# Modulated transformer blocks with retention, attention, convolution and gated feed-forward layers

A Trainium2 kernel in raw Bass, and a series of changes to it. Each change is traced through the code, then its result is given.

The kernel streams weight chunks into two `raw` slots; ScalarE copies each chunk to `WH` in float32r, VectorE writes the remainder to `WL`, and TensorE multiplies with `mm3`, which takes the high-high, high-low and low-high products. Activations are split the same way, for example by `norm_hi` on ScalarE and `norm_lo` on VectorE, which work through a four-slot `tmp` buffer. Matmul results go to eight PSUM banks that ScalarE and VectorE read. Order between engines, and in many places between instructions of one engine, is made by explicit counting semaphores: `hi_done` and `lo_done` count chunks, `mm_done` counts 16 per chunk, and `bank_free` counts banks given back.

## The inputs

The reference program's inputs, by name, type and shape:

~~~text
x: float32 [1, 512, 1024]
c: float32 [1, 1024]
ctx: float32 [1, 256, 1024]
c_ctx: float32 [1024]
w_ada: float32 [1, 1024, 6144]
b_ada: float32 [1, 6144]
g_mix_pre: float32 [1, 1024]
g_mix_post: float32 [1, 1024]
g_ffn_pre: float32 [1, 1024]
g_ffn_post: float32 [1, 1024]
w_in: float32 [1, 1024, 2560]
ret_decay_fwd: float32 [1, 4]
ret_decay_bwd: float32 [1, 4]
w_out: float32 [1, 1024, 1024]
w_up: float32 [1, 1024, 5632]
conv_w: float32 [1, 3, 5632]
conv_b: float32 [1, 5632]
w_down: float32 [1, 2816, 1024]
c_2: float32 [1, 1024]
ada_w_2: float32 [1, 1024, 6144]
ada_b_2: float32 [1, 6144]
pre_mix_g_2: float32 [1, 1024]
post_mix_g_2: float32 [1, 1024]
pre_ffn_g_2: float32 [1, 1024]
post_ffn_g_2: float32 [1, 1024]
w_in_2: float32 [1, 1024, 4608]
conv_w_2: float32 [1, 31, 512]
conv_b_2: float32 [1, 512]
conv_ln_g_2: float32 [1, 512]
conv_ln_b_2: float32 [1, 512]
w_conv_out_2: float32 [1, 512, 1024]
w_att_out_2: float32 [1, 512, 1024]
w_o_2: float32 [1, 1024, 1024]
w_ffn_in_2: float32 [1, 1024, 5632]
w_ffn_out_2: float32 [1, 2816, 1024]
~~~

## The kernel

This version passes the check below. Parts that the changes do not touch are left out, as marked.

~~~python
from contextlib import ExitStack
import numpy as np
import concourse.bass as bass
from concourse import mybir
P = 128
D, L, LC = 1024, 512, 256
KT = D // P
TT, TC = L // P, LC // P
HEADS, HD = 4, 128
RET = HEADS * HD
GROUPS = 4
FF = ((8 * D // 3 + 127) // 128) * 128
FT = FF // P
ROW = 64
NH2, HD2 = 8, 64
CW = 512
CT = CW // P
TAPS = 31
EPS = 1e-6
CH = 2048
NEG = -1e30
C_KV, C_Q, C_F, C_DFT, C_G = 0, 4, 6, 8, 10
C_OUT = 12
C_UP = 16
C_DOWN = C_UP + FT
C_U = C_DOWN + 12
C_K2, C_V2, C_Q2, C_GATES = C_U + 4, C_U + 6, C_U + 8, C_U + 10
C_MERGE = C_GATES + 8
C_O = C_MERGE + 4
C_UP2 = C_O + 4
C_DOWN2 = C_UP2 + FT
N_CHUNKS = C_DOWN2 + 12
ADA_FIRST = 8
ADA_LATER = 40
JOBS_UP = 14
JOBS_DOWN = JOBS_UP + FT // 2
VECS = [("c", KT), ("cc", KT), ("c2", KT), ("b_ada", 48), ("b_ada2", 48), ("g0", KT), ("p0", KT), ("g1", KT),
        ("p1", KT), ("g2", KT), ("p2", KT), ("g3", KT), ("p3", KT), ("cw", 3 * 2 * FT), ("cb", 2 * FT),
        ("cw2", TAPS * CT), ("cb2", CT), ("lng", CT), ("lnb", CT), ("dec", 2 * HEADS), ("mpos", 2 * TC)]
VAT = {}
# ... lines 41 to 44 left out
NV = _at
B_OUT, B_UP = 0, KT
B_DOWN = B_UP + 2 * FT
B_U = B_DOWN + KT
B_K2, B_V2, B_Q2, B_MERGE = B_U + 8, B_U + 12, B_U + 16, B_U + 20
B_O = B_MERGE + 16
B_UP2 = B_O + KT
B_DOWN2 = B_UP2 + 2 * FT
SHIFT_AT, SCALE_AT, GATE_AT = {1: 8, 2: 32, 3: 56}, {1: 16, 2: 40, 3: 64}, {0: 0, 1: 24, 2: 48, 3: 72}
Z_BANKS = (0, 1, 2, 3, 6, 7)
SP_AT = (0, P, 3 * P, 6 * P)
BAND = L + (TT - 1) * P
def build(nc, weights, ada, x_t, ctx_t, vecs, rope, band, pos, csd, masks, out):
    F, R = mybir.dt.float32, mybir.dt.float32r
    ALU, ACT = mybir.AluOpType, mybir.ActivationFunctionType
    mult, add, sub = ALU.mult, ALU.add, ALU.subtract
    stack = ExitStack()
    with stack:
        KB = 1024
        base = [(nc.sbuf_base + 31) // 32 * 32]
        def fix(name, shape, dt=F):
            size = int(np.prod(shape[1:])) * 4
            t = nc.alloc_sbuf_tensor_at(name, shape, dt, offset=base[0])
            base[0] += (size + 31) // 32 * 32
            return t
        def over(name, shape, at, dt=F):
            return nc.alloc_sbuf_tensor_at(name, shape, dt, offset=int(at))
# ... lines 72 to 75 left out
        WH, WL = fix("WH", [P, 2, CH], R), fix("WL", [P, 2, CH], R)
# ... lines 77 to 93 left out
        U = base[0]
# ... lines 95 to 125 left out
        GH, GL = over("GH", [P, FT, L], U, R), over("GL", [P, FT, L], U + 44 * KB, R)
# ... lines 127 to 146 left out
        bank = [stack.enter_context(nc.psum_tensor(f"bank{i}", [P, 512], F)) for i in range(8)]
        sems = {}
        class Sems:
            def __getattr__(self, name):
                if name not in sems:
                    sems[name] = stack.enter_context(nc.semaphore(name))
                return sems[name]
        s = Sems()
        adaf_in = [stack.enter_context(nc.semaphore(f"adaf{i}_in")) for i in range(ADA_FIRST)]
        raw_in = [stack.enter_context(nc.semaphore(f"raw{i}_in")) for i in range(2)]
        ada_in = [stack.enter_context(nc.semaphore(f"ada_half{i}_in")) for i in range(2)]
        def v(name, i, n=1):
            return vec[:, VAT[name] + i:VAT[name] + i + n]
        def step(n, of):
            return 1 if n < of - 1 else 17 - of
        def done(c, n, of):
            return 16 * c + (n + 1 if n < of - 1 else 16)
        def dft_done(g):
            return 16 * C_DFT + g + 1 if g < GROUPS - 1 else 16 * (C_DFT + 2)
        block = stack.enter_context(nc.Block())
        class Chain:
            def __init__(self, eng, sem):
                self.eng, self.sem, self.n, self.extra = eng, sem, 0, None
            def link(self, ins):
                self.n += 1
                ins.then_inc(self.sem, 1)
                self.eng.wait_ge(self.sem, self.n if self.extra is None else self.extra + self.n)
            def enter(self, i, per):
                self.extra, self.start, self.per = i * per, self.n, per
            def leave(self, passes):
                assert self.n - self.start == self.per, self.n - self.start
                self.n, self.extra = self.start + passes * self.per, None
# ... lines 179 to 198 left out
            def load_chunk(c, slot):
                sp.wait_ge(s.lo_done, c - 1)
                sp.dma_start(raw[:, slot, :], weights[c]).then_inc(raw_in[slot], 16)
            def load_half_job(a, j):
                sp.wait_ge(s.ada_read, 2 * a + (j - 1))
                sp.dma_start(ada_half[:, j, :], ada[a + ADA_FIRST, :, j * (CH // 2):(j + 1) * (CH // 2)])\
                    .then_inc(ada_in[j], 16)
            def load_job(a):
                for j in range(2):
                    load_half_job(a, j)
# ... lines 209 to 242 left out
        def _(pool):
            nc.gpsimd.memset(eps[:, :], EPS).then_inc(s.eps_ready, 1)
            nc.gpsimd.memset(ones[:, :], 1.0).then_inc(s.ones_ready, 1)
        @block.scalar
        def _(act):
            A = nc.scalar.activation
            own = Chain(act, s.act_own)
            def split_hi(c, slot, first=False):
                act.wait_ge(raw_in[slot], c * 8 + 16 - 8 * slot)
                if not first:
                    act.wait_ge(s.mm_done, 16 * c - 16)
                A(WH[:, slot, :], raw[:, slot, :], ACT.Copy).then_inc(s.hi_done, 1)
            def norm_hi(m, tmp, hi, width, mul_s, done_s, shift):
                for k in range(KT):
                    act.wait_ge(mul_s, m * KT + k + 1)
                    A(hi[:, k, :], tmp[:, k % 4, 0:width], ACT.Identity, bias=shift(k)).then_inc(done_s, 1)
            def inverse_root(to, mean_of, scale, ready):
                own.link(A(to, mean_of, ACT.Ln, bias=eps[:, :], scale=scale))
                A(to, to, ACT.Exp, scale=-0.5).then_inc(ready, 1)
            def pin_ln_exp():
                act.preload_act_table_set("natural_log_exp_and_others")
            act.wait_ge(s.vec_in, 16)
            A(csil[:, :, 0], v("c", 0, KT), ACT.Silu).then_inc(s.csil_ready, 1)
            A(csil[:, :, 1], v("cc", 0, KT), ACT.Silu).then_inc(s.csil_ready, 1)
            A(csil2[:, :], v("c2", 0, KT), ACT.Silu).then_inc(s.csil_ready, 1)
            pin_ln_exp()
            act.wait_ge(s.ctx_in, 16)
            for k in range(KT):
                if k >= 3:
                    act.wait_ge(s.csq_used, k - 2)
                A(scratch[:, k % 2, 0:LC] if k else csqacc[:, :], ctxT[:, k, :], ACT.Square).then_inc(s.csq_ready, 1)
            act.wait_ge(s.x_in, 32)
            for k in range(KT):
                if k == 1:
                    act.wait_ge(s.csq_used, KT - 1)
                if k >= 3:
                    act.wait_ge(s.xsq0_used, k - 2)
                A(scratch[:, k % 2, :] if k else sqacc[:, :], xT[:, k, :], ACT.Square).then_inc(s.xsq0_ready, 1)
            def squares_of_x(m):
                for k in range(KT):
                    act.wait_ge(s.x_new, (m - 1) * KT + k + 1)
                    if k < 2:
                        act.wait_ge(s.ystat_done, m)
                    else:
                        act.wait_ge(s.xsq_used, (m - 1) * KT + k - 1)
                    A(scratch[:, k % 2, :], xT[:, k, :], ACT.Square).then_inc(s.xsq_ready, 1)
            act.wait_ge(s.cstat_done, 1)
            act.wait_ge(s.eps_ready, 1)
            inverse_root(crstd[:, :], bank[6][:, 0:LC], 1.0 / D, s.croot_ready)
            act.wait_ge(s.lg_abs, 1)
            own.link(A(lg[:, 1, :], lg[:, 1, :], ACT.Exp))
            A(lg[:, 1, :], lg[:, 1, :], ACT.Ln, bias=1.0).then_inc(s.lg_ln, 1)
            act.wait_ge(s.lg_ready, 1)
            for d in range(2):
                for h in range(HEADS):
                    A(zeta[:, d, h, :], v("mpos", d * TC, TC), ACT.Exp,
                      scale=lg[:, 0, d * HEADS + h:d * HEADS + h + 1]).then_inc(s.zeta_exp, 1)
            act.wait_ge(s.xstat_done, 1)
            inverse_root(rstd[:, :], bank[5][:, :], 1.0 / D, s.xroot_ready)
            for q in range(4):
                act.wait_ge(s.mod0_sum, 2 * q + 2)
                A(m0row[:, 4 * P * q:4 * P * (q + 1)], bank[q][0:2, :], ACT.Copy).then_inc(s.mod0_row, 1)
                if q == 2:
                    act.wait_ge(s.csd_in, 16)
                    A(csdH[:, :], csd_in[:, :], ACT.Copy).then_inc(s.csd_hi, 1)
                    split_hi(0, 0, True)
            act.wait_ge(s.mod0_ready, 2)
            norm_hi(0, tmp0, hH, L, s.norm_mul, s.h_hi, lambda k: mod0[:, k, 0:1])
            norm_hi(0, tmp0, hcH, LC, s.cnorm_mul, s.hc_hi, lambda k: mod0[:, k, 1:2])
            act.wait_ge(s.hc_lo, KT)
            def rope_tile(i, tmp, pb, dst, head, done, swapped, summed, hi):
                act.wait_ge(s.mm_done, done)
                if i >= 2:
                    act.wait_ge(summed, i - 1)
                A(tmp[0:64, i % 2, :], pb[64:128, :], ACT.Copy)
                A(tmp[64:128, i % 2, :], pb[0:64, :], ACT.Copy).then_inc(swapped, 1)
                act.wait_ge(summed, i + 1)
                A(dst[:, head, :], tmp[:, 2 + i % 2, :], ACT.Copy).then_inc(hi, 1)
            def states_hi(p):
                act.wait_ge(s.state_done, p + 1)
                A(sH[:, :, 2 * p:2 * p + 2, :],
                  bank[3][:, :].rearrange("p (d h e) -> p d h e", d=2, h=2), ACT.Copy).then_inc(s.state_hi, 1)
            for p in range(2):
                split_hi(2 * p + 1, 1, p == 0)
# ... lines 327 to 330 left out
                for tt in range(TC):
                    act.wait_ge(s.kc_scaled, 2 * p + tt + 1)
                    if p:
                        act.wait_ge(s.state_done, p)
                    A(kcH[:, tt, :, :], kctmp[:, :, :], ACT.Copy).then_inc(s.kc_hi, 1)
                split_hi(2 * p + 2, 0)
                for n in range(2):
                    act.wait_ge(s.mm_done, done(2 * p + 1, n, 3))
                    A(vH[:, 2 * n:2 * n + 2, 256 * p:256 * p + 256],
                      bank[n][:, :].rearrange("p (t e) -> p t e", t=2), ACT.Copy).then_inc(s.v_hi, 1)
                act.wait_ge(s.mm_done, done(2 * p + 1, 2, 3))
                A(vcH[:, :, :], bank[2][:, :].rearrange("p (t e) -> p t e", t=2), ACT.Copy).then_inc(s.vc_hi, 1)
            for p in range(2):
                split_hi(C_Q + p + 1, 1 - p)
# ... lines 345 to 349 left out
            def decays(h):
                act.wait_ge(s.decay_arg, h + 1)
                A(decay[h % 2][:, :], decay[h % 2][:, :], ACT.Exp).then_inc(s.decay_ready, 1)
            def token_decays(h):
                if h:
                    act.wait_ge(s.cross_read, h)
                A(xi[:, 0, :], posT[:, :], ACT.Exp, scale=lg[:, 0, h:h + 1]).then_inc(s.xi_ready, 1)
                A(xi[:, 1, :], posT[:, :], ACT.Exp, scale=lg[:, 1, HEADS + h:HEADS + h + 1],
                  bias=lg[:, 2, HEADS + h:HEADS + h + 1]).then_inc(s.xi_ready, 1)
            def o_square(h):
                act.wait_ge(s.o_sum, h + 1)
                A(scratch[:, 1, :], oT[:, h, :], ACT.Square).then_inc(s.osq_ready, 1)
            def o_root(h):
                act.wait_ge(s.ostat_done, h + 1)
                if h:
                    act.wait_ge(s.o_norm, h)
                inverse_root(rstd[:, :], bank[1][:, :], 1.0 / HD, s.oroot_ready)
# ... lines 367 to 406 left out
            for p in range(2):
                split_hi(C_G + p + 1, 1 - p)
                for n in range(2):
                    i = 2 * p + n
                    act.wait_ge(s.mm_done, done(C_G + p, n, 2))
                    if i >= 2:
                        act.wait_ge(s.mix_lo, GROUPS + i - 1)
                    A(scratch[:, i % 2, :], bank[n][:, :], ACT.Silu).then_inc(s.g_silu, 1)
                    act.wait_ge(s.g_mul, i + 1)
                    A(mixH[:, i, :], scratch[:, i % 2, :], ACT.Copy).then_inc(s.mix_hi, 1)
            def out_squares(m, n, done_at):
                act.wait_ge(s.mm_done, done_at)
                if n >= 3:
                    act.wait_ge(s.ysq_used, 6 * m + n - 2)
                elif m == 0:
                    act.wait_ge(s.mix_lo, KT)
                elif m == 2:
                    act.wait_ge(s.mg_lo, KT)
                to = sqacc[:, :] if n == 0 else scratch[:, n % 2, :]
                A(to, bank[n % 4][:, :], ACT.Square).then_inc(s.ysq_ready, 1)
            def out_root(m):
                act.wait_ge(s.ystat_done, m + 1)
                inverse_root(rstd[:, :], bank[4][:, :], 1.0 / D, s.root_ready)
# ... lines 430 to 437 left out
                pin_ln_exp()
                for p in range(4):
                    for j in range(3):
                        if 3 * p + j != skip:
                            split_hi(c0 + 3 * p + j + 1, (3 * p + j + 1) % 2)
                    for n in range(2):
                        out_squares(m, 2 * p + n, done(c0 + 3 * p + 2, n, 2))
                out_root(m)
            def x_root(m):
                act.wait_ge(s.xsq_used, m * KT)
                if m:
                    act.wait_ge(s.x_new, m * KT)
                inverse_root(rstd[:, :], bank[5][:, :], 1.0 / D, s.xroot_ready)
            def next_norm(m):
                squares_of_x(m)
                x_root(m)
                act.wait_ge(s.gm_ready, m)
                at = SHIFT_AT[m]
                norm_hi(m, tmp1, hH, L, s.norm_mul, s.h_hi, lambda k: mod[:, at + k:at + k + 1])
# ... lines 457 to 460 left out
            with act.Fori(0, FT // 2) as i:
                for j in range(2):
                    for x, tmp in enumerate((tA, tB)):
# ... lines 464 to 466 left out
                        A(tmp[:, j, :], bank[2 * j + x][:, :], ACT.Identity, bias=vec[:, bass.ds(2 * i + b, 1)],
                          scale=vec[:, bass.ds(2 * i + w, 1)]).then_inc(s.conv_mid, 1)
                    split_hi(2 * i + (C_UP + j + 2), j)
                    act.wait_ge(s.bank_free, 4 * i + (B_UP + 2 * j + 1))
                    A(tA[:, j, :], tA[:, j, :], ACT.Silu).then_inc(s.ffn_silu, 1)
                    act.wait_ge(s.ffn_mul, 2 * i + j + 1)
                    A(GH[:, bass.ds(2 * i + j, 1), :], tB[:, j:j + 1, :], ACT.Copy).then_inc(s.ffn_hi, 1)
            down_square(1, C_DOWN, 0)
            next_norm(2)
            for i in range(4):
# ... lines 477 to 480 left out
                else:
                    act.wait_ge(s.h_lo, 3 * KT)
                A(scratch[:, i % 2, :], bank[2 * (i % 2) + 1][:, :], ACT.Sigmoid).then_inc(s.u_sig, 1)
            for c0, ready in ((C_K2, s.k2_hi), (C_V2, s.v2_hi), (C_Q2, s.q2_hi)):
                for i in range(4):
# ... lines 486 to 489 left out
                    if c0 == C_K2:
                        A(k2H[:, i, :], bank[i][:, :], ACT.Copy).then_inc(ready, 1)
                    elif c0 == C_V2:
                        A(v2H[:, 2 * n:2 * n + 2, 256 * (i // 2):256 * (i // 2) + 256],
                          bank[i][:, :].rearrange("p (t e) -> p t e", t=2), ACT.Copy).then_inc(ready, 1)
                    else:
                        A(q2H[:, i, :], bank[i][:, :], ACT.Copy, scale=HD2 ** -0.5).then_inc(ready, 1)
            for p in range(8):
                split_hi(C_GATES + p + 1, (p + 1) % 2)
                for n in range(2):
                    i = 2 * p + n
                    act.wait_ge(s.mm_done, done(C_GATES + p, n, 2))
                    A(gates[:, i, :], bank[i % 4][:, :], ACT.Sigmoid).then_inc(s.gate_sig, 1)
                if p == 6:
                    for k in range(CT):
                        act.wait_ge(s.ln_center, k + 1)
                        A(lnsq[:, k, :], cacc[:, k, :], ACT.Square).then_inc(s.lnsq_ready, 1)
            pin_ln_exp()
            act.wait_ge(s.mask_in, 16)
            A(maskR[:, :, :], mask_in[:, :, :], ACT.Copy).then_inc(s.mask_ready, 1)
            for i in range(4 * NH2 + 4):
                k = i - 4
                z, sp_, w = bank[Z_BANKS[i % 6]], sptmp[:, i % 2, 0:P * (i % 4 + 1)], P * (i % 4 + 1)
                if i < 4 * NH2:
                    act.wait_ge(s.z_done, i + 1)
                    if i >= 2:
                        act.wait_ge(s.sp_sum, i - 1)
                    A(sp_, z[:, 0:w], ACT.Abs).then_inc(s.sp_abs, 1)
# ... lines 518 to 524 left out
                if i < 4 * NH2:
                    act.wait_ge(s.sp_abs, i + 1)
                    A(sp_, sp_, ACT.Exp, scale=-1.0).then_inc(s.sp_exp, 1)
                if k >= 0:
                    act.wait_ge(s.at_exp, k + 1)
                    if k >= 2:
                        act.wait_ge(s.pv2_done, k - 1)
                    A(atH[:, k % 2, 0:w], atF[:, k % 2, 0:w], ACT.Copy).then_inc(s.at_hi, 1)
                if i < 4 * NH2:
                    act.wait_ge(s.sp_exp, i + 1)
                    A(sp_, sp_, ACT.Ln, bias=1.0).then_inc(s.sp_ln, 1)
                if i == 1:
                    act.wait_ge(s.lnvar_done, 1)
                    inverse_root(rstd[:, :], bank[5][:, :], 1.0 / CW, s.lnroot_ready)
            act.preload_act_table(ACT.Silu)
            act.wait_ge(s.ln_mul, CT)
            for k in range(CT):
                A(cacc[:, k, :], cacc[:, k, :], ACT.Silu, scale=v("lng", k), bias=v("lnb", k)).then_inc(s.c_silu, 1)
            for k in range(CT):
                act.wait_ge(s.c_silu, k + 1)
                A(cH[:, k, :], cacc[:, k, :], ACT.Copy).then_inc(s.c_hi, 1)
            for p in range(4):
                split_hi(C_MERGE + p + 1, (p + 1) % 2)
                for n in (2 * p, 2 * p + 1):
                    act.wait_ge(s.mg_sum, n + 1)
                    A(mgH[:, n, :], scratch[:, 0, :], ACT.Copy).then_inc(s.mg_hi, 1)
            out_norm_square(2, C_O)
            next_norm(3)
            act.preload_act_table(ACT.Silu)
            with act.Fori(0, FT // 2) as i:
                for j in range(2):
                    split_hi(2 * i + (C_UP2 + j + 1), 1 - j)
                    act.wait_ge(s.mm_done, 32 * i + done(C_UP2 + j, 0, 2))
                    A(tA[:, j, :], bank[2 * j][:, :], ACT.Silu).then_inc(s.ffn2_silu, 1)
                    act.wait_ge(s.bank_free, 4 * i + (B_UP2 + 2 * j + 2))
                    A(GH[:, bass.ds(2 * i + j, 1), :], tB[:, j:j + 1, :], ACT.Copy).then_inc(s.ffn2_hi, 1)
            down_square(3, C_DOWN2, 11)
        @block.vector
        def _(dve):
            V = nc.vector
            TT_, TS, STT = V.tensor_tensor, V.tensor_scalar, V.scalar_tensor_tensor
            own = Chain(dve, s.dve_own)
            def split_lo(c, slot):
                dve.wait_ge(s.hi_done, c + 1)
                TT_(WL[:, slot, :], raw[:, slot, :], WH[:, slot, :], sub).then_inc(s.lo_done, 1)
            def ada_half_job(a, slot, half, c_col):
                dve.wait_ge(ada_in[half], 16 * a + 16)
# ... lines 572 to 582 left out
            def ada_job(a, slot, c_col, first=False):
                if not first:
                    dve.wait_ge(s.ada_summed, a - 1)
                for half in range(2):
                    ada_half_job(a, slot, half, c_col)
            ada_next = [0]
            def ada_now():
                a = ada_next[0]
                ada_next[0] += 1
                ada_job(a, a % 2, (lambda k: csil[:, k, 0:1]) if a < 16 else (lambda k: csil2[:, k:k + 1]), a < 2)
            def norm_lo(m, tmp, src, width, hi, lo, shift, gain, mul_s, hi_s, lo_s, root=rstd):
                for k in range(KT + 2):
                    if k < KT:
                        if k >= 4:
                            dve.wait_ge(lo_s, m * KT + k - 3)
                        STT(tmp[:, k % 4, 0:width], src[:, k, :], gain(k), root[:, 0:width], mult, mult)\
                            .then_inc(mul_s, 1)
                    if k >= 2:
                        q = k - 2
                        dve.wait_ge(hi_s, m * KT + q + 1)
                        STT(lo[:, q, :], tmp[:, q % 4, 0:width], shift(q), hi[:, q, :], add, sub).then_inc(lo_s, 1)
            dve.wait_ge(s.vec_in, 16)
            dec = v("dec", 0, 2 * HEADS)
            STT(lg[:, 1, :], dec, -1.0, dec, mult, ALU.min).then_inc(s.lg_abs, 1)
            own.link(TS(lg[:, 0, :], dec, 0.0, None, ALU.min))
            for acc, width, ready, used in ((csqacc, LC, s.csq_ready, s.csq_used), (sqacc, L, s.xsq0_ready, s.xsq0_used)):
                for k in range(1, KT):
                    dve.wait_ge(ready, k + 1)
                    if k > 1:
                        dve.wait_ge(used, k - 1)
                    TT_(acc[:, :], acc[:, :], scratch[:, k % 2, 0:width], add).then_inc(used, 1)
            dve.wait_ge(s.lg_ln, 1)
            own.link(TT_(lg[:, 0, :], lg[:, 0, :], lg[:, 1, :], sub))
            TS(lg[:, 1, :], lg[:, 0, :], -1.0, None, mult)
            TS(lg[:, 2, :], lg[:, 0, :], float(L + 1), None, mult).then_inc(s.lg_ready, 1)
            dve.wait_ge(s.csil_ready, 3)
            for i in range(FT // 2):
                own.link(V.tensor_copy(csil_up[:, i, :], csil[:, :, 0] if JOBS_UP + i < 16 else csil2[:, :]))
            dve.wait_ge(s.zeta_exp, 2 * HEADS)
            own.link(TS(zeta[:, :, :, :], zeta[:, :, :, :], HD ** -0.5, None, mult))
            dve.wait_ge(s.csd_hi, 1)
            TT_(csdL[:, :], csd_in[:, :], csdH[:, :], sub).then_inc(s.csd_lo, 1)
            split_lo(0, 0)
            dve.wait_ge(s.mod0_done, 4)
            for j in range(2):
                b3 = bank[4][:, 0:32].rearrange("p (n j) -> p n j", j=2)
                own.link(TT_(mod0[:, :, j], b3[:, :, j], v("b_ada", 0, 16), add))
                STT(gm[:, j, :], mod0[:, 8:16, j], 1.0, v("g0", 0, KT), add, mult).then_inc(s.mod0_ready, 1)
            dve.wait_ge(s.mod0_ready, 2)
            dve.wait_ge(s.xroot_ready, 1)
            norm_lo(0, tmp0, xT, L, hH, hL, lambda k: mod0[:, k, 0:1], lambda k: gm[:, 0, k:k + 1],
                    s.norm_mul, s.h_hi, s.h_lo)
            dve.wait_ge(s.h_lo, KT)
            dve.wait_ge(s.croot_ready, 1)
            norm_lo(0, tmp0, ctxT, LC, hcH, hcL, lambda k: mod0[:, k, 1:2], lambda k: gm[:, 1, k:k + 1],
                    s.cnorm_mul, s.hc_hi, s.hc_lo, crstd)
            dve.wait_ge(s.hc_lo, KT)
            def rope_tile(i, tmp, pb, hi, lo, head, done_at, swapped, summed, hi_s, lo_s):
                dve.wait_ge(s.mm_done, done_at)
                if i == 0:
                    dve.wait_ge(s.rope_in, 16)
                dve.wait_ge(swapped, i + 1)
                TT_(tmp[:, 2 + i % 2, :], pb[:, :], ropeT[:, 0, :], mult)
                own.link(TT_(tmp[:, i % 2, :], tmp[:, i % 2, :], ropeT[:, 1, :], mult))
                TT_(tmp[:, 2 + i % 2, :], tmp[:, 2 + i % 2, :], tmp[:, i % 2, :], add).then_inc(summed, 1)
                dve.wait_ge(hi_s, i + 1)
                TT_(lo[:, head, :], tmp[:, 2 + i % 2, :], hi[:, head, :], sub).then_inc(lo_s, 1)
            def states_lo(p):
                dve.wait_ge(s.state_hi, p + 1)
                TT_(sL[:, :, 2 * p:2 * p + 2, :], bank[3][:, :].rearrange("p (d h e) -> p d h e", d=2, h=2),
                    sH[:, :, 2 * p:2 * p + 2, :], sub).then_inc(s.state_lo, 1)
            for p in range(2):
                split_lo(2 * p + 1, 1)
# ... lines 656 to 660 left out
                for tt in range(TC):
# ... lines 662 to 669 left out
                    dve.wait_ge(s.kc_hi, 2 * p + tt + 1)
                    TT_(kcL[:, tt, :, :], kctmp[:, :, :], kcH[:, tt, :, :], sub).then_inc(s.kc_lo, 1)
                ada_now()
                split_lo(2 * p + 2, 0)
                for n in range(2):
                    dve.wait_ge(s.v_hi, 2 * p + n + 1)
                    TT_(vL[:, 2 * n:2 * n + 2, 256 * p:256 * p + 256],
                        bank[n][:, :].rearrange("p (t e) -> p t e", t=2),
                        vH[:, 2 * n:2 * n + 2, 256 * p:256 * p + 256], sub).then_inc(s.v_lo, 1)
                dve.wait_ge(s.vc_hi, p + 1)
                TT_(vcL[:, :, :], bank[2][:, :].rearrange("p (t e) -> p t e", t=2), vcH[:, :, :], sub)\
# ... lines 681 to 691 left out
            def decay_args(h):
                if h >= 2:
                    dve.wait_ge(s.a_mul, TT * (h - 1))
                own.link(TS(decay[h % 2][:, :], bandT[:, :], lg[:, 1, HEADS + h:HEADS + h + 1], None, mult))
                STT(decay[h % 2][:, :], bandT[:, :], lg[:, 0, h:h + 1], decay[h % 2][:, :], mult, ALU.min)\
                    .then_inc(s.decay_arg, 1)
# ... lines 698 to 704 left out
            def cross_sum(h):
                dve.wait_ge(s.cross_read, h + 1)
                own.link(TT_(comb[:, :], comb[:, :], scratch[:, 0, :], add))
            def o_add(h):
                dve.wait_ge(s.pv_done, TT * h + TT)
                TT_(oT[:, h, :], bank[6 if h % 2 == 0 else 0][:, :], comb[:, :], add).then_inc(s.o_sum, 1)
            def o_scale(h):
                dve.wait_ge(s.oroot_ready, h + 1)
                TT_(oT[:, h, :], oT[:, h, :], rstd[:, :], mult).then_inc(s.o_norm, 1)
# ... lines 714 to 771 left out
            def post_gain(m):
                at = GATE_AT[m]
                own.link(TT_(gp[:, :], mod[:, at:at + KT], v(f"p{m}", 0, KT), mult))
# ... lines 775 to 797 left out
            def out_phase(m, c0, free0, jobs=0):
                post_gain(m)
                for p in range(4):
                    split_lo(c0 + p + 1, (p + 1) % 2)
                    for _ in range(jobs):
                        ada_now()
                    out_tile(m, 2 * p)
                    out_tile(m, 2 * p + 1)
                add_and_norm(m, free0)
# ... lines 807 to 818 left out
            def modulation(summed, a, b, read):
                dve.wait_ge(s.ada_summed, summed)
                bias = v("b_ada", 16 + a, b - a) if b <= 32 else v("b_ada2", a - 32, b - a)
                TT_(mod[:, a:b], bank[7][:, a:b], bias, add).then_inc(s.mod_read, 1)
                dve.wait_ge(s.mod_read, read)
# ... lines 824 to 865 left out
            def conv_taps(count):
                for _ in range(count):
# ... lines 868 to 873 left out
                    if shift == 0:
                        dve.wait_ge(s.bank_free, B_K2)
                        TS(cacc[:, k, :], uT[:, k, :], w, v("cb2", k), mult, add).then_inc(s.conv_tap, 1)
                    else:
                        dve.wait_ge(s.conv_tap, o - 3)
                        STT(cacc[:, k, shift:L], uT[:, k, 0:L - shift], w, cacc[:, k, shift:L], mult, add)\
                            .then_inc(s.conv_tap, 1)
            for c0, ready in ((C_K2, s.k2_hi), (C_V2, s.v2_hi), (C_Q2, s.q2_hi)):
                for i in range(4):
                    c, n = c0 + i // 2, i % 2
                    if n == 0:
                        split_lo(c + 1, (c + 1) % 2)
                        conv_taps(10)
                    dve.wait_ge(ready, i + 1)
                    if c0 == C_K2:
                        ins = TT_(k2L[:, i, :], bank[i][:, :], k2H[:, i, :], sub)
# ... lines 890 to 896 left out
            for p in range(8):
                split_lo(C_GATES + p + 1, (p + 1) % 2)
                conv_taps(11)
                if p == 6:
                    assert conv_n[0] == TAPS * CT
                    dve.wait_ge(s.lnsum_done, 1)
                    own.link(TS(rstd[:, :], bank[6][:, :], 1.0 / CW, None, mult))
                    for k in range(CT):
                        TT_(cacc[:, k, :], cacc[:, k, :], rstd[:, :], sub).then_inc(s.ln_center, 1)
            for i in range(4 * NH2 + 6):
                if i == 4:
                    dve.wait_ge(s.lnroot_ready, 1)
                    for k in range(CT):
                        TT_(cacc[:, k, :], cacc[:, k, :], rstd[:, :], mult).then_inc(s.ln_mul, 1)
                if 0 <= i - 1 < 4 * NH2:
                    k = i - 1
                    w = P * (k % 4 + 1)
                    dve.wait_ge(s.sp_ln, k + 1)
                    if k >= 2:
                        dve.wait_ge(s.sp_lo, k - 1)
                    STT(spF[:, k % 2, 0:w], bank[Z_BANKS[k % 6]][:, 0:w], 0.0, sptmp[:, k % 2, 0:w], ALU.max, add)\
                        .then_inc(s.sp_sum, 1)
                    at = SP_AT[k % 4]
# ... lines 920 to 927 left out
                if 0 <= i - 4 < 4 * NH2:
                    k = i - 4
                    w = P * (k % 4 + 1)
                    dve.wait_ge(s.at_hi, k + 1)
                    TT_(atL[:, k % 2, 0:w], atF[:, k % 2, 0:w], atH[:, k % 2, 0:w], sub).then_inc(s.at_lo, 1)
                if i >= 9 and i % 4 == 1:
                    h = (i - 9) // 4
                    r = 64 * (h % 2)
                    dve.wait_ge(s.pv2_done, 4 * h + 4)
                    V.tensor_copy(q2H[r:r + 64, h // 2, :], bank[4 + h % 2][r:r + 64, :]).then_inc(s.o2_hi, 1)
                    dve.wait_ge(s.o2_hi, h + 1)
                    TT_(q2L[r:r + 64, h // 2, :], bank[4 + h % 2][r:r + 64, :], q2H[r:r + 64, h // 2, :], sub)\
                        .then_inc(s.o2_lo, 1)
            for k in range(CT):
                dve.wait_ge(s.c_hi, k + 1)
                TT_(cL[:, k, :], cacc[:, k, :], cH[:, k, :], sub).then_inc(s.c_lo, 1)
            for p in range(4):
                split_lo(C_MERGE + p + 1, (p + 1) % 2)
                for x in range(2):
                    n = 2 * p + x
                    dve.wait_ge(s.mm_done, done(C_MERGE + p, x, 2))
                    if n:
                        dve.wait_ge(s.mg_lo, n)
                    TT_(scratch[:, 0, :], gates[:, n, :], bank[2 * x][:, :], mult)
                    TT_(scratch[:, 1, :], gates[:, 8 + n, :], bank[2 * x + 1][:, :], mult).then_inc(s.bank_free, 2)
                    dve.wait_ge(s.bank_free, B_MERGE + 2 * (n + 1))
                    TT_(scratch[:, 0, :], scratch[:, 0, :], scratch[:, 1, :], add).then_inc(s.mg_sum, 1)
                    dve.wait_ge(s.mg_hi, n + 1)
                    TT_(mgL[:, n, :], scratch[:, 0, :], mgH[:, n, :], sub).then_inc(s.mg_lo, 1)
            out_phase(2, C_O, B_O)
            with dve.Fori(0, FT // 2) as i:
# ... lines 959 to 968 left out
        def _(pe):
            mm = nc.tensor.matmul
            def mm3(o, lh, ll, rh, rl, start, stop, skip=False):
                mm(o, lh, rh, start=start, stop=False, skip_group_check=skip)
                mm(o, lh, rl, start=False, stop=False, skip_group_check=skip)
                return mm(o, ll, rh, start=False, stop=stop, skip_group_check=skip)
            def have(c):
                pe.wait_ge(s.lo_done, c + 1)
            def wblock(slot, k, a, b):
                return WH[:, slot, 256 * k + a:256 * k + b], WL[:, slot, 256 * k + a:256 * k + b]
            def project(o, slot, n, src_h, src_l, ks, start=True, stop=True, ready=None):
                for x, (kb, k) in enumerate(ks):
                    if ready is not None:
                        pe.wait_ge(ready[0], ready[1] + k + 1)
                    wh, wl = wblock(slot, kb, P * n, P * n + P)
                    ins = mm3(o, wh, wl, src_h[:, k, :], src_l[:, k, :], start and x == 0, stop and x == len(ks) - 1)
                return ins
            ALL = [(k, k) for k in range(KT)]
            ada_next = [0]
            def ada_sum(a, slot, col):
                pe.wait_ge(s.ada_read, 2 * a + 2)
                for j in range(2):
                    ins = mm(bank[7][:, col(j)], ada_acc[:, slot, P * j:P * j + P], ones[:, 0:1], start=True, stop=True,
                             skip_group_check=True)
                ins.then_inc(s.ada_summed, 1)
# ... lines 994 to 1092 left out
            def o_stat(h):
                pe.wait_ge(s.osq_ready, h + 1)
                if h:
                    pe.wait_ge(s.oroot_ready, h)
                mm(bank[1][:, :], ones[:, :], scratch[:, 1, :], start=True, stop=True).then_inc(s.ostat_done, 1)
# ... lines 1098 to 1175 left out
            def out_stat(m):
                pe.wait_ge(s.ysq_used, 6 * m + 6)
                mm(bank[4][:, :], ones[:, :], sqacc[:, :], start=True, stop=False)
                pe.wait_ge(s.ysq_ready, (m + 1) * KT)
                mm(bank[4][:, :], ones[:, :], scratch[:, 1, :], start=False, stop=True).then_inc(s.ystat_done, 1)
            def x_stats(m):
                for k in range(KT):
                    pe.wait_ge(s.xsq_ready, (m - 1) * KT + k + 1)
                    mm(bank[5][:, :], ones[:, :], scratch[:, k % 2, :], start=(k == 0), stop=(k == KT - 1))\
                        .then_inc(s.xsq_used, 1)
            def free(t):
                pe.wait_ge(s.bank_free, t - 3)
            def out_phase(m, c0, free0, src_h, src_l, ready, jobs=0):
                for p in range(4):
                    have(c0 + p)
                    for n in range(2):
                        t = 2 * p + n
                        if free0 + t >= 4:
                            free(free0 + t)
                        else:
                            pe.wait_ge(s.g_silu, 4)
                        project(bank[t % 4][:, :], p % 2, n, src_h, src_l, ALL, ready=ready)\
                            .then_inc(s.mm_done, step(n, 2))
                    for _ in range(jobs):
                        ada_now()
                out_stat(m)
                if m < 3:
                    x_stats(m + 1)
# ... lines 1204 to 1241 left out
            for i in range(4):
                have(C_U + i)
                for x in range(2):
                    free(B_U + 2 * i + x)
                    project(bank[2 * (i % 2) + x][:, :], i % 2, x, hH, hL, ALL,
                            ready=(s.h_lo, 2 * KT) if i == x == 0 else None).then_inc(s.mm_done, step(x, 2))
                a = JOBS_DOWN + 11 + i
                ada_sum(a, (a + 1) % 2, lambda jj: slice(2 * a + jj, 2 * a + jj + 1))
# ... lines 1250 to 1264 left out
                    ins.then_inc(s.mm_done, step(n, 2))
            for i in range(16):
                if i % 2 == 0:
                    have(C_GATES + i // 2)
                if i < 4:
                    free(B_MERGE + i)
                else:
                    pe.wait_ge(s.gate_sig, i - 3)
                project(bank[i % 4][:, :], (i // 2) % 2, i % 2, hH, hL, ALL).then_inc(s.mm_done, step(i % 2, 2))
                if i == 12:
                    pe.wait_ge(s.conv_tap, TAPS * CT)
                    for k in range(CT):
                        ins = mm(bank[6][:, :], ones[:, :], cacc[:, k, :], start=(k == 0), stop=(k == CT - 1))
                    ins.then_inc(s.lnsum_done, 1)
                if i == 14:
                    for k in range(CT):
                        pe.wait_ge(s.lnsq_ready, k + 1)
                        ins = mm(bank[5][:, :], ones[:, :], lnsq[:, k, :], start=(k == 0), stop=(k == CT - 1))
                    ins.then_inc(s.lnvar_done, 1)
            pe.wait_ge(s.mask_ready, 1)
            pe.wait_ge(s.bank_free, B_MERGE)
            pe.wait_ge(s.ln_center, 1)
            for i in range(4 * NH2 + 5):
                if i < 4 * NH2:
                    h, x = divmod(i, 4)
                    j, w = 3 - x, P * (x + 1)
                    r = slice(64 * (h % 2), 64 * (h % 2) + 64)
                    if i < 4:
                        pe.wait_ge(s.gate_sig, 13 + i)
                    if i >= 6:
                        pe.wait_ge(s.at_exp, i - 5)
                    z = bank[Z_BANKS[i % 6]]
# ... lines 1297 to 1299 left out
                    mm(z[:, 0:P], maskR[:, 0, :], maskR[:, 1, :], start=False, stop=True,
                       skip_group_check=True).then_inc(s.z_done, 1)
                if 0 <= i - 3 < 4 * NH2:
                    k = i - 3
# ... lines 1304 to 1309 left out
                        mm(o, lhs, spH[slot][:, at:at + wy], start=False, stop=False, skip_group_check=True)
                        ins = mm(o, lhs, spL[slot][:, at:at + wy], start=False, stop=(y == x), skip_group_check=True)
                    ins.then_inc(s.arg_done, 1)
                if i >= 5:
                    k = i - 5
                    h, x = divmod(k, 4)
                    pe.wait_ge(s.at_lo, k + 1)
                    if x == 0 and h >= 2:
                        pe.wait_ge(s.o2_lo, h - 1)
                    if x == 0 and h == 1:
                        pe.wait_ge(s.lnroot_ready, 1)
                    hs = slice(P * (h // 2), P * (h // 2) + P)
                    w = P * (x + 1)
                    mm3(bank[4 + h % 2][:, L - w:L], v2H[:, 3 - x, hs], v2L[:, 3 - x, hs], atH[:, k % 2, 0:w],
                        atL[:, k % 2, 0:w], x == 0, x == 3, True).then_inc(s.pv2_done, 1)
            pe.wait_ge(s.at_exp, 4 * NH2)
            for p in range(4):
                have(C_MERGE + p)
                for x in range(2):
                    for y in (1, 0):
                        if 2 * p + x >= 2:
                            free(B_MERGE + 4 * p + 2 * x + 1)
                        src = (cH, cL) if y == 0 else (q2H, q2L)
                        if p == x == 0:
                            pe.wait_ge(s.o2_lo, NH2) if y else pe.wait_ge(s.c_lo, CT)
                        ins = project(bank[2 * x + y][:, :], p % 2, x, *src, [(4 * y + k, k) for k in range(4)])
                    ins.then_inc(s.mm_done, step(x, 2))
            out_phase(2, C_O, B_O, mgH, mgL, (s.mg_lo, 0))
            with pe.Fori(0, FT // 2) as i:
                for j in range(2):
                    have(2 * i + (C_UP2 + j))
                    for x in range(2):
                        pe.wait_ge(s.bank_free, 4 * i + (B_UP2 + 2 * j + x - 3))
                        project(bank[2 * j + x][:, :], j, x, hH, hL, ALL,
                                ready=(s.h_lo, 3 * KT) if j == x == 0 else None).then_inc(s.mm_done, step(x, 2))
            down_phase(3, C_DOWN2, B_DOWN2, s.ffn2_lo)
def tiles(w, cols):
    k = w.shape[0] // P
    return np.concatenate([w[:, c].reshape(k, P, -1) for c in cols], axis=2).transpose(1, 0, 2)
def col(i, width=P):
    return slice(i * width, (i + 1) * width)
def weight_stream(w_in, w_out, w_up, w_down, w_in2, w_conv, w_att, w_o, w_ffn_in, w_ffn_out, dft):
    out = np.zeros((N_CHUNKS, P, CH), np.float32)
    def put(c, w, cols, at=0):
        t = tiles(w, cols)
        out[c, :, at:at + t.shape[1] * 256] = t.reshape(P, -1)
# ... lines 1356 to 1400 left out
def kernel(x, c, ctx, c_ctx, w_ada, b_ada, g_mix_pre, g_mix_post, g_ffn_pre, g_ffn_post, w_in,
# ... lines 1402 to 1406 left out
    def vt(a):
        return np.asarray(a).reshape(-1, P).T
    def feature_major(a, n):
        return np.ascontiguousarray(np.asarray(a).reshape(n, KT, P).transpose(2, 1, 0))
# ... lines 1411 to 1426 left out
    args = {k: nc.dram_tensor(k, a.shape, mybir.dt.float32, kind="ExternalInput").ap() for k, a in arrays.items()}
    out = nc.dram_tensor("out_t", (P, KT, L), mybir.dt.float32, kind="ExternalOutput").ap()
# ... lines 1429 to 1432 left out
~~~

## The check

Each version is built for the chip and then run in the instruction-level simulator with its race detector on. The run must end, and the outputs must be finite and agree with the reference within bounds. A version can fail by a data race (a PSUM bank conflict among them), a semaphore race, a deadlock, NaN or inf, wrong values, a read of memory that it has not written, or a refusal by the build. The simulator fills memory that was never written with NaN and refuses most reads of bytes that still belong to an earlier tile.

## Change 1, to the kernel above

This one passes the check and is taken as given; later changes start from it.

~~~diff
--- before.py
+++ after.py
@@ -297,15 +297,14 @@
                 for h in range(HEADS):
                     A(zeta[:, d, h, :], v("mpos", d * TC, TC), ACT.Exp,
                       scale=lg[:, 0, d * HEADS + h:d * HEADS + h + 1]).then_inc(s.zeta_exp, 1)
+            act.wait_ge(s.csd_in, 16)
+            A(csdH[:, :], csd_in[:, :], ACT.Copy).then_inc(s.csd_hi, 1)
+            split_hi(0, 0, True)
             act.wait_ge(s.xstat_done, 1)
             inverse_root(rstd[:, :], bank[5][:, :], 1.0 / D, s.xroot_ready)
             for q in range(4):
                 act.wait_ge(s.mod0_sum, 2 * q + 2)
                 A(m0row[:, 4 * P * q:4 * P * (q + 1)], bank[q][0:2, :], ACT.Copy).then_inc(s.mod0_row, 1)
-                if q == 2:
-                    act.wait_ge(s.csd_in, 16)
-                    A(csdH[:, :], csd_in[:, :], ACT.Copy).then_inc(s.csd_hi, 1)
-                    split_hi(0, 0, True)
             act.wait_ge(s.mod0_ready, 2)
             norm_hi(0, tmp0, hH, L, s.norm_mul, s.h_hi, lambda k: mod0[:, k, 0:1])
             norm_hi(0, tmp0, hcH, LC, s.cnorm_mul, s.hc_hi, lambda k: mod0[:, k, 1:2])
@@ -505,6 +504,14 @@
                         act.wait_ge(s.ln_center, k + 1)
                         A(lnsq[:, k, :], cacc[:, k, :], ACT.Square).then_inc(s.lnsq_ready, 1)
             pin_ln_exp()
+            act.wait_ge(s.lnvar_done, 1)
+            inverse_root(rstd[:, :], bank[5][:, :], 1.0 / CW, s.lnroot_ready)
+            act.preload_act_table(ACT.Silu)
+            for k in range(CT):
+                act.wait_ge(s.ln_mul, k + 1)
+                own.link(A(cacc[:, k, :], cacc[:, k, :], ACT.Silu, scale=v("lng", k), bias=v("lnb", k)))
+                A(cH[:, k, :], cacc[:, k, :], ACT.Copy).then_inc(s.c_hi, 1)
+            pin_ln_exp()
             act.wait_ge(s.mask_in, 16)
             A(maskR[:, :, :], mask_in[:, :, :], ACT.Copy).then_inc(s.mask_ready, 1)
             for i in range(4 * NH2 + 4):
@@ -533,16 +540,6 @@
                 if i < 4 * NH2:
                     act.wait_ge(s.sp_exp, i + 1)
                     A(sp_, sp_, ACT.Ln, bias=1.0).then_inc(s.sp_ln, 1)
-                if i == 1:
-                    act.wait_ge(s.lnvar_done, 1)
-                    inverse_root(rstd[:, :], bank[5][:, :], 1.0 / CW, s.lnroot_ready)
-            act.preload_act_table(ACT.Silu)
-            act.wait_ge(s.ln_mul, CT)
-            for k in range(CT):
-                A(cacc[:, k, :], cacc[:, k, :], ACT.Silu, scale=v("lng", k), bias=v("lnb", k)).then_inc(s.c_silu, 1)
-            for k in range(CT):
-                act.wait_ge(s.c_silu, k + 1)
-                A(cH[:, k, :], cacc[:, k, :], ACT.Copy).then_inc(s.c_hi, 1)
             for p in range(4):
                 split_hi(C_MERGE + p + 1, (p + 1) % 2)
                 for n in (2 * p, 2 * p + 1):
@@ -903,11 +900,13 @@
                     own.link(TS(rstd[:, :], bank[6][:, :], 1.0 / CW, None, mult))
                     for k in range(CT):
                         TT_(cacc[:, k, :], cacc[:, k, :], rstd[:, :], sub).then_inc(s.ln_center, 1)
+            dve.wait_ge(s.lnroot_ready, 1)
+            for k in range(CT):
+                TT_(cacc[:, k, :], cacc[:, k, :], rstd[:, :], mult).then_inc(s.ln_mul, 1)
+            for k in range(CT):
+                dve.wait_ge(s.c_hi, k + 1)
+                TT_(cL[:, k, :], cacc[:, k, :], cH[:, k, :], sub).then_inc(s.c_lo, 1)
             for i in range(4 * NH2 + 6):
-                if i == 4:
-                    dve.wait_ge(s.lnroot_ready, 1)
-                    for k in range(CT):
-                        TT_(cacc[:, k, :], cacc[:, k, :], rstd[:, :], mult).then_inc(s.ln_mul, 1)
                 if 0 <= i - 1 < 4 * NH2:
                     k = i - 1
                     w = P * (k % 4 + 1)
@@ -938,9 +937,6 @@
                     dve.wait_ge(s.o2_hi, h + 1)
                     TT_(q2L[r:r + 64, h // 2, :], bank[4 + h % 2][r:r + 64, :], q2H[r:r + 64, h // 2, :], sub)\
                         .then_inc(s.o2_lo, 1)
-            for k in range(CT):
-                dve.wait_ge(s.c_hi, k + 1)
-                TT_(cL[:, k, :], cacc[:, k, :], cH[:, k, :], sub).then_inc(s.c_lo, 1)
             for p in range(4):
                 split_lo(C_MERGE + p + 1, (p + 1) % 2)
                 for x in range(2):
@@ -1284,6 +1280,7 @@
             pe.wait_ge(s.mask_ready, 1)
             pe.wait_ge(s.bank_free, B_MERGE)
             pe.wait_ge(s.ln_center, 1)
+            pe.wait_ge(s.lnroot_ready, 1)
             for i in range(4 * NH2 + 5):
                 if i < 4 * NH2:
                     h, x = divmod(i, 4)
@@ -1316,22 +1313,20 @@
                     pe.wait_ge(s.at_lo, k + 1)
                     if x == 0 and h >= 2:
                         pe.wait_ge(s.o2_lo, h - 1)
-                    if x == 0 and h == 1:
-                        pe.wait_ge(s.lnroot_ready, 1)
                     hs = slice(P * (h // 2), P * (h // 2) + P)
                     w = P * (x + 1)
                     mm3(bank[4 + h % 2][:, L - w:L], v2H[:, 3 - x, hs], v2L[:, 3 - x, hs], atH[:, k % 2, 0:w],
                         atL[:, k % 2, 0:w], x == 0, x == 3, True).then_inc(s.pv2_done, 1)
             pe.wait_ge(s.at_exp, 4 * NH2)
+            pe.wait_ge(s.c_lo, CT)
             for p in range(4):
                 have(C_MERGE + p)
                 for x in range(2):
-                    for y in (1, 0):
-                        if 2 * p + x >= 2:
-                            free(B_MERGE + 4 * p + 2 * x + 1)
+                    for y in range(2):
+                        free(B_MERGE + 4 * p + 2 * x + y) if 4 * p + 2 * x + y >= 4 else None
                         src = (cH, cL) if y == 0 else (q2H, q2L)
-                        if p == x == 0:
-                            pe.wait_ge(s.o2_lo, NH2) if y else pe.wait_ge(s.c_lo, CT)
+                        if p == x == 0 and y == 1:
+                            pe.wait_ge(s.o2_lo, NH2)
                         ins = project(bank[2 * x + y][:, :], p % 2, x, *src, [(4 * y + k, k) for k in range(4)])
                     ins.then_inc(s.mm_done, step(x, 2))
             out_phase(2, C_O, B_O, mgH, mgL, (s.mg_lo, 0))
~~~

## Change 2, on top of change 1

~~~diff
--- before.py
+++ after.py
@@ -1267,20 +1267,8 @@
                 else:
                     pe.wait_ge(s.gate_sig, i - 3)
                 project(bank[i % 4][:, :], (i // 2) % 2, i % 2, hH, hL, ALL).then_inc(s.mm_done, step(i % 2, 2))
-                if i == 12:
-                    pe.wait_ge(s.conv_tap, TAPS * CT)
-                    for k in range(CT):
-                        ins = mm(bank[6][:, :], ones[:, :], cacc[:, k, :], start=(k == 0), stop=(k == CT - 1))
-                    ins.then_inc(s.lnsum_done, 1)
-                if i == 14:
-                    for k in range(CT):
-                        pe.wait_ge(s.lnsq_ready, k + 1)
-                        ins = mm(bank[5][:, :], ones[:, :], lnsq[:, k, :], start=(k == 0), stop=(k == CT - 1))
-                    ins.then_inc(s.lnvar_done, 1)
             pe.wait_ge(s.mask_ready, 1)
             pe.wait_ge(s.bank_free, B_MERGE)
-            pe.wait_ge(s.ln_center, 1)
-            pe.wait_ge(s.lnroot_ready, 1)
             for i in range(4 * NH2 + 5):
                 if i < 4 * NH2:
                     h, x = divmod(i, 4)
@@ -1317,6 +1305,16 @@
                     w = P * (x + 1)
                     mm3(bank[4 + h % 2][:, L - w:L], v2H[:, 3 - x, hs], v2L[:, 3 - x, hs], atH[:, k % 2, 0:w],
                         atL[:, k % 2, 0:w], x == 0, x == 3, True).then_inc(s.pv2_done, 1)
+            pe.wait_ge(s.conv_tap, TAPS * CT)
+            for k in range(CT):
+                ins = mm(bank[6][:, :], ones[:, :], cacc[:, k, :], start=(k == 0), stop=(k == CT - 1))
+            ins.then_inc(s.lnsum_done, 1)
+            for k in range(CT):
+                pe.wait_ge(s.lnsq_ready, k + 1)
+                if k == 0:
+                    pe.wait_ge(s.o2_lo, NH2)
+                mm(bank[5][:, :], ones[:, :], scratch[:, k % 2, :], start=(k == 0), stop=(k == CT - 1))\
+                    .then_inc(s.lnsq_used if k < CT - 1 else s.lnvar_done, 1)
             pe.wait_ge(s.at_exp, 4 * NH2)
             pe.wait_ge(s.c_lo, CT)
             for p in range(4):
@@ -1325,8 +1323,6 @@
                     for y in range(2):
                         free(B_MERGE + 4 * p + 2 * x + y) if 4 * p + 2 * x + y >= 4 else None
                         src = (cH, cL) if y == 0 else (q2H, q2L)
-                        if p == x == 0 and y == 1:
-                            pe.wait_ge(s.o2_lo, NH2)
                         ins = project(bank[2 * x + y][:, :], p % 2, x, *src, [(4 * y + k, k) for k in range(4)])
                     ins.then_inc(s.mm_done, step(x, 2))
             out_phase(2, C_O, B_O, mgH, mgL, (s.mg_lo, 0))
~~~

The change moves TensorE's layer-norm sum and variance matmuls behind the attention loop, reads scratch instead of lnsq for the variance, and drops or moves the related waits. Two things are to be checked: whether scratch holds the squares that lnsq_ready announces when the variance matmuls read it, and whether lnsum_done can be raised without TensorE first needing mask_ready from an engine that waits for it.

ScalarE still writes `A(lnsq[:, k, :], cacc[:, k, :], ACT.Square).then_inc(s.lnsq_ready, 1)`, four squares in four slots of lnsq. The moved matmuls wait for that count but read `scratch[:, k % 2, :]`, two slots that this Square does not name as its output. The count therefore announces other data than the matmuls read, and the variance would be wrong. These matmuls stand behind the attention loop, so TensorE must first get through it.

TensorE issues its 16 gate projections; the largest gate_sig they need is 12. Before their `if p == 6` blocks ScalarE has raised 14 and VectorE has issued the split of the last gate chunk. TensorE then stops at `pe.wait_ge(s.mask_ready, 1)`. ScalarE raises mask_ready after its gate loop, but at p == 6 it waits for ln_center >= 1. VectorE raises ln_center only after `dve.wait_ge(s.lnsum_done, 1)`, also at p == 6.

lnsum_done now comes from TensorE behind the attention loop, which lies behind mask_ready. TensorE waits for ScalarE, ScalarE for VectorE and VectorE for TensorE, with mask_ready, ln_center and lnsum_done all at 0. The wrong operand is never reached.

Verdict: it deadlocks.

Result: the version deadlocked.

~~~text
DeadlockException: Deadlock detected!
simulate(): machine quiescent with 21 timeline(s) still parked — deadlock:
  core 0 I-1261: parked on SemWait { wait: SyncWait { sync_type: semaphore, id: 201, ant_name: Some("ln_center"), wait_mode: sem_ge_imm, wait_value: Some(1), wait_reg: None }, receive_overhead_ns: 8 }
  core 0 I-1263: parked on DeviceAcquire { device: Engine { engine: Activation, component: WAIT_STAGE }, role: OTHER, parts: DeviceParts { mask: 65535, mode: 0 } }
  core 0 I-1265: parked on DeviceAcquire { device: Engine { engine: Activation, component: WAIT_STAGE }, role: OTHER, parts: DeviceParts { mask: 65535, mode: 0 } }
  core 0 I-1267: parked on DeviceAcquire { device: Engine { engine: Activation, component: WAIT_STAGE }, role: OTHER, parts: DeviceParts { mask: 65535, mode: 0 } }
[cut]
~~~

## Change 3, on top of change 1

~~~diff
--- before.py
+++ after.py
@@ -633,7 +633,6 @@
             dve.wait_ge(s.croot_ready, 1)
             norm_lo(0, tmp0, ctxT, LC, hcH, hcL, lambda k: mod0[:, k, 1:2], lambda k: gm[:, 1, k:k + 1],
                     s.cnorm_mul, s.hc_hi, s.hc_lo, crstd)
-            dve.wait_ge(s.hc_lo, KT)
             def rope_tile(i, tmp, pb, hi, lo, head, done_at, swapped, summed, hi_s, lo_s):
                 dve.wait_ge(s.mm_done, done_at)
                 if i == 0:
~~~

The change removes VectorE's wait for hc_lo to reach KT after the context norm_lo call. Two things are to be checked: whether every reader of hcL on another engine is ordered behind the hc_lo increments by a wait of its own, and whether VectorE's next writes, starting with split_lo and the rope tiles, are ordered after norm_lo's last accesses to any bytes they share with tmp0.

`norm_lo` writes hcL eight times, each with `.then_inc(lo_s, 1)`, so hc_lo = 8 = KT marks the last write. The removed line held back only VectorE's later instructions. The next one is `split_lo(1, 1)`, which opens with `dve.wait_ge(s.hi_done, c + 1)`, here hi_done >= 2. The first increment is `split_hi(0, 0, True)`; the second is `split_hi(1, 1, True)`, which ScalarE reaches only past its own `act.wait_ge(s.hc_lo, KT)`, still in place. Every count that VectorE raises after `norm_lo` therefore still implies hc_lo = 8. A reader of hcL ordered through such a count keeps its order, and one that waits on hc_lo directly never used the removed line.

The same chain covers tmp0. The Trainium skill's PSUM page says that an increment attached to an engine instruction fires on its completion, so at hc_lo = 8 the last read of tmp0 by `norm_lo` has finished. Each such read also waited for hc_hi, so ScalarE's reads are finished too. VectorE's write to WL and its rope writes come after hi_done >= 2, and ScalarE's rope writes come after its own hc_lo wait, whatever bytes they share with tmp0.

Verdict: it passes the check.

Result: the version passed the check.

## Change 4, on top of change 1

~~~diff
--- before.py
+++ after.py
@@ -306,9 +306,11 @@
                 act.wait_ge(s.mod0_sum, 2 * q + 2)
                 A(m0row[:, 4 * P * q:4 * P * (q + 1)], bank[q][0:2, :], ACT.Copy).then_inc(s.mod0_row, 1)
             act.wait_ge(s.mod0_ready, 2)
+            norm_hi(0, tmp0, hcH, LC, s.cnorm_mul, s.hc_hi, lambda k: mod0[:, k, 1:2])
+            act.wait_ge(s.cnorm_mul, KT)
+            act.wait_ge(s.xsq_used, KT)
+            inverse_root(rstd[:, :], bank[5][:, :], 1.0 / D, s.xroot_ready)
             norm_hi(0, tmp0, hH, L, s.norm_mul, s.h_hi, lambda k: mod0[:, k, 0:1])
-            norm_hi(0, tmp0, hcH, LC, s.cnorm_mul, s.hc_hi, lambda k: mod0[:, k, 1:2])
-            act.wait_ge(s.hc_lo, KT)
             def rope_tile(i, tmp, pb, dst, head, done, swapped, summed, hi):
                 act.wait_ge(s.mm_done, done)
                 if i >= 2:
@@ -443,7 +445,7 @@
                         out_squares(m, 2 * p + n, done(c0 + 3 * p + 2, n, 2))
                 out_root(m)
             def x_root(m):
-                act.wait_ge(s.xsq_used, m * KT)
+                act.wait_ge(s.xsq_used, (m + 1) * KT)
                 if m:
                     act.wait_ge(s.x_new, m * KT)
                 inverse_root(rstd[:, :], bank[5][:, :], 1.0 / D, s.xroot_ready)
@@ -499,18 +501,6 @@
                     i = 2 * p + n
                     act.wait_ge(s.mm_done, done(C_GATES + p, n, 2))
                     A(gates[:, i, :], bank[i % 4][:, :], ACT.Sigmoid).then_inc(s.gate_sig, 1)
-                if p == 6:
-                    for k in range(CT):
-                        act.wait_ge(s.ln_center, k + 1)
-                        A(lnsq[:, k, :], cacc[:, k, :], ACT.Square).then_inc(s.lnsq_ready, 1)
-            pin_ln_exp()
-            act.wait_ge(s.lnvar_done, 1)
-            inverse_root(rstd[:, :], bank[5][:, :], 1.0 / CW, s.lnroot_ready)
-            act.preload_act_table(ACT.Silu)
-            for k in range(CT):
-                act.wait_ge(s.ln_mul, k + 1)
-                own.link(A(cacc[:, k, :], cacc[:, k, :], ACT.Silu, scale=v("lng", k), bias=v("lnb", k)))
-                A(cH[:, k, :], cacc[:, k, :], ACT.Copy).then_inc(s.c_hi, 1)
             pin_ln_exp()
             act.wait_ge(s.mask_in, 16)
             A(maskR[:, :, :], mask_in[:, :, :], ACT.Copy).then_inc(s.mask_ready, 1)
~~~

On ScalarE, the change runs the context norm_hi first, adds a second inverse_root into rstd, drops the hc_lo wait, raises x_root's count, and removes the lnsq, lnroot and cH steps. Two things are to be checked: whether ScalarE's norm_hi order can progress against VectorE's norm_lo order through cnorm_mul and h_hi, and whether lnsq_ready, lnroot_ready and c_hi still reach the counts awaited.

VectorE's order is unchanged: `norm_lo` for xT first, then `dve.wait_ge(s.h_lo, KT)`, then `norm_lo` for ctxT. The xT call needs xroot_ready >= 1, which the first `inverse_root` into rstd supplies. It issues its multiplications for k = 0, 1 and 2, taking norm_mul to 3, and at k = 2 reaches `dve.wait_ge(hi_s, m * KT + q + 1)`, that is h_hi >= 1.

ScalarE now runs the context `norm_hi` first, and its k = 0 step waits for cnorm_mul >= 1. cnorm_mul is raised by VectorE's second `norm_lo`, behind h_hi; h_hi is raised by ScalarE's second `norm_hi`, behind cnorm_mul. Both stand at 0, so the circle is closed, and TensorE gets no h_lo.

For the second place, TensorE waits for lnsq_ready up to 4 and lnroot_ready 1, and VectorE for lnroot_ready 1 and c_hi up to 4. The diff deletes the ScalarE lines that raised them. The new `act.wait_ge(s.xsq_used, KT)` also needs TensorE's `x_stats(1)`, which lies behind `have(C_OUT)` and so behind `split_lo` calls that VectorE makes after both `norm_lo` calls. All these waits come later in the program than the first circle.

Verdict: it deadlocks.

Result: the version deadlocked.

~~~text
DeadlockException: Deadlock detected!
simulate(): machine quiescent with 60 timeline(s) still parked — deadlock:
  core 0 I-174: parked on SemWait { wait: SyncWait { sync_type: semaphore, id: 120, ant_name: Some("lo_done"), wait_mode: sem_ge_imm, wait_value: Some(2), wait_reg: None }, receive_overhead_ns: 0 }
  core 0 I-2023: parked on SemWait { wait: SyncWait { sync_type: semaphore, id: 151, ant_name: Some("h_hi"), wait_mode: sem_ge_imm, wait_value: Some(1), wait_reg: None }, receive_overhead_ns: 7 }
  core 0 I-2024: parked on DeviceAcquire { device: Engine { engine: DVE, component: WAIT_STAGE }, role: OTHER, parts: DeviceParts { mask: 65535, mode: 0 } }
  core 0 I-2026: parked on DeviceAcquire { device: Engine { engine: DVE, component: WAIT_STAGE }, role: OTHER, parts: DeviceParts { mask: 65535, mode: 0 } }
[cut]
~~~
